# A change to a kernel

A Trainium2 kernel in raw Bass. Each change is traced through the code before it is run; then its result is given, and at the end why.

## The inputs

From the reference program:

~~~python
D_MODEL = 1024
BATCH = 1
SEQ = 256
DEPTH = 2
GRID_W = 64
CTX_LEN = 256
N_MOD = 9
D_FF = 2816
RMS_EPS = 1e-6
NEG_INF = -1e30
ROPE_THETA = 10000.0
N_MIX_GROUPS = 4
GROUP_W = D_MODEL // N_MIX_GROUPS
MIX_W = N_MIX_GROUPS * GROUP_W
MLA_HEADS = 4
MLA_NOPE = 64
MLA_ROPE = 32
MLA_V = GROUP_W // MLA_HEADS
MLA_Q_LORA = 256
MLA_KV_LORA = 128
MLA_QBLK = 128
NAT_HEADS = 4
NAT_HD = GROUP_W // NAT_HEADS
NAT_KR = 8
NAT_KC = 16
GDN_HEADS = 4
GDN_DK = 64
GDN_DV = GROUP_W // GDN_HEADS
GDN_CHUNK = 64
SSM_HEADS = 4
SSM_P = GROUP_W // SSM_HEADS
SSM_GROUPS = 2
SSM_STATE = 128
SSM_CHUNK = 128
CONV_K = 5
MLA_COLS = MLA_Q_LORA + MLA_KV_LORA + MLA_ROPE
NAT_COLS = 3 * GROUP_W
GDN_QK = GDN_HEADS * GDN_DK
GDN_QKV = 2 * GDN_QK + GDN_HEADS * GDN_DV
GDN_COLS = GDN_QKV + GROUP_W + 4 * GDN_HEADS
SSM_XBC = GROUP_W + 2 * SSM_GROUPS * SSM_STATE
SSM_COLS = GROUP_W + SSM_XBC + 2 * SSM_HEADS
IN_COLS = MLA_COLS + NAT_COLS + GDN_COLS + SSM_COLS
~~~

The reference program's inputs, by name, type and shape:

~~~text
x: float32 [1, 256, 1024]
c: float32 [1, 1024]
ctx: float32 [1, 256, 1024]
c_ctx: float32 [1024]
w_mod: float32 [2, 1024, 9216]
b_mod: float32 [2, 9216]
norm_g: float32 [2, 6, 1024]
ffn1_w1: float32 [2, 1024, 2816]
ffn1_w3: float32 [2, 1024, 2816]
ffn1_w2: float32 [2, 2816, 1024]
ffn2_w1: float32 [2, 1024, 2816]
ffn2_w3: float32 [2, 1024, 2816]
ffn2_w2: float32 [2, 2816, 1024]
w_in: float32 [2, 1024, 3256]
w_out: float32 [2, 1024, 1024]
mla_gq: float32 [2, 256]
mla_gkv: float32 [2, 128]
mla_wuq: float32 [2, 256, 384]
mla_wukv: float32 [2, 128, 512]
mla_gout: float32 [2, 256]
nat_rpb: float32 [2, 4, 15, 31]
nat_gout: float32 [2, 256]
gdn_conv_w: float32 [2, 5, 768]
gdn_a_log: float32 [2, 2, 4]
gdn_dt_bias: float32 [2, 2, 4]
gdn_gnorm: float32 [2, 64]
ssm_conv_w: float32 [2, 5, 768]
ssm_conv_b: float32 [2, 768]
ssm_a_log: float32 [2, 2, 4]
ssm_dt_bias: float32 [2, 2, 4]
ssm_d: float32 [2, 4]
ssm_gnorm: float32 [2, 256]
~~~

## The kernel

This version passes the check below. Parts that the changes do not touch are left out, as marked.

~~~python
from contextlib import ExitStack
import numpy as np
import concourse.bass as bass
from concourse import mybir
F32 = mybir.dt.float32
F32R = mybir.dt.float32r
ALU = mybir.AluOpType
ACT = mybir.ActivationFunctionType
AX = mybir.AxisListType.X
P = 128
RING = 4
SLOT = 8 * 272
# ... lines 13 to 40 left out
    first = np.clip(q - window // 2, 0, grid_w - window)
# ... lines 42 to 66 left out
def trunk(nc, out, consts, x, c, ctx, c_ctx, w_mod, b_mod, norm_g, ffn1_w1, ffn1_w3, ffn1_w2,
# ... lines 68 to 70 left out
    LAYERS, D, _ = w_in.shape
# ... lines 72 to 79 left out
    NH = 4
    ROWS, RW = 4, 64
    NT = T // P
    MLA_SCALE, NAT_SCALE, GDN_SCALE = 96 ** -0.5, 64 ** -0.5, 64 ** -0.5
    PARTS = 2
    HB = FB // PARTS
# ... lines 86 to 89 left out
    IN_WIDTH = [sum(w for _, w in ranges) for ranges in IN_PIECES]
    OUT_PIECES = D // 256
    FFN_PIECES = [(f"{way}{part}", count) for part in range(PARTS) for way, count in (("up", HB), ("down", KC))]
    MOD_PLAN = {("start", 0): 8, ("ffn0", 0): 9, ("ffn1", 0): 3, ("gap0", 0): 3, ("mix", 0): 27, ("gap1", 0): 3,
                ("gap2", 0): 3, ("gap0", 1): 3, ("mix", 1): 13}
# ... lines 95 to 118 left out
    MOD_FIRST, MOD_PIECE = {}, []
    for place, count in MOD_PLAN.items():
        MOD_FIRST[place] = len(MOD_PIECE)
# ... lines 122 to 129 left out
    with es:
# ... lines 131 to 143 left out
        gpar = sb("gpar", [P, LAYERS, 36])
# ... lines 145 to 149 left out
        epsc = sb("epsc", [P, 2])
        std = sb("std", [P, 64])
        rst = sb("rst", [P, 64])
        gates = sb("gates", [P, 12, NT, 16])
        small = sb("small", [P, 64])
        mlaw = sb("mlaw", [P, 2 * 384 + 512])
        ps = [es.enter_context(nc.psum_tensor(f"bank{b}", [P, 512], F32)) for b in range(8)]
        sems = {}
        def sem(name):
            if name not in sems:
                sems[name] = es.enter_context(nc.semaphore(name))
            return sems[name]
# ... lines 162 to 166 left out
        def view(at, *shape, parts=slice(0, P)):
            n = int(np.prod(shape))
            v = arena[parts, at:at + n]
            if len(shape) == 1:
                return v
            names = "abcd"[:len(shape)]
            return v.rearrange(f"p ({' '.join(names)}) -> p {' '.join(names)}",
                               **{k: s for k, s in zip(names, shape)})
# ... lines 175 to 187 left out
        convT = view(0, 12, T)
        zgG = view(6144, NT, 272)
        zgS = view(7232, NT, 264)
# ... lines 191 to 198 left out
        CIN = 4
# ... lines 200 to 209 left out
        AT = view(20576, 2, NT, NH * P)
# ... lines 211 to 220 left out
        k_tm = view(10336, NT, 256)
        b_tm = view(17504, NT, 256)
        v_tm = convT[:, 4:6, :].rearrange("p b (t n) -> p t b n", t=NT)
        x_tm = convT[:, 6:8, :].rearrange("p b (t n) -> p t b n", t=NT)
        o_tm = view(8288, NT, 256)
        y_tm = view(9312, NT, 256)
        sdec = view(19552, 2, NH * P)
        S_g = view(24672, 4, P)
        r_g = view(25184, 2, 256)
        vn_g = view(25696, 2, 256)
        kd_g = view(26208, 2, 256)
# ... lines 232 to 237 stand in the diff
        fin_sq = view(20576, 2, NT, 256)
        xin = view(0, NT, D)
# ... lines 240 to 255 left out
        def linked(eng, s):
            count = [0]
            def link(ins):
                count[0] += 1
                ins.then_inc(s, 1)
                eng.wait_ge(s, count[0])
            return link
# ... lines 263 to 269 left out
        row_copied, row_turned, mod_copied = sem("row_copied"), sem("row_turned"), sem("mod_copied")
# ... lines 271 to 299 left out
        def tile_of(d, n):
            return n if d == 0 else B_TILE[n]
# ... lines 302 to 312 left out
        def first_out(l):
            return 0 if l < LAYERS - 1 else CTX
# ... lines 315 to 318 left out
        def state_only(l, n):
            return n * P < first_out(l)
        def outputs_before(l, n):
            return NT * l + n - sum(state_only(l, i) for i in range(n))
        POOL_ADDS = (2, 5)
        POST_BANK, PRE_BANK = 5, 4
# ... lines 325 to 328 left out
        def halves(l, after):
            return (0, 1) if l < LAYERS - 1 or not after else (1,)
# ... lines 331 to 338 left out
        def wait_x(eng, q, m):
            if m in POOL_ADDS:
                eng.wait_ge(x_added, len(POOL_ADDS) * q + POOL_ADDS.index(m) + 1)
            else:
                eng.wait_ge(x_ready, (KC - len(POOL_ADDS)) * q + m + 1 - sum(a < m for a in POOL_ADDS))
# ... lines 344 to 346 left out
        def gap_mods(l, j):
            place = (f"gap{j}", l)
            if place not in MOD_PLAN:
                return [(None, None)] * len(GAP_BANKS)
            return [(MOD_FIRST[place] + i, ps[b]) for i, b in enumerate(GAP_BANKS)]
        def quadrants(hs):
            return slice(64 * hs[0], P)
        def ysq_of(j):
# ... lines 355 to 366 stand in the diff
        def level_mod(l, half):
            mods = mix_mods(l)[1]
            i, rest = divmod(half - 8, 8 // len(mods))
            return (mods[i], ps[i % 2]) if half >= 8 and rest == 0 and i < len(mods) else (None, None)
# ... lines 371 to 378 left out
        def _(sp):
            def piece(n, srcs):
# ... lines 381 to 386 left out
                for dst, src in srcs:
                    sp.dma_start(dst, src).then_inc(weights_landed[n % RING], 16)
# ... lines 389 to 400 left out
            def up_srcs(w1, w3, part):
                def srcs(p, n):
                    dst = ring[:, n % RING, 0:2048].rearrange("p (w k n) -> p w k n", w=2, k=KC)
# ... lines 404 to 406 left out
            def down_srcs(w2, part):
                def srcs(p, n):
                    dst = cols(n, HB, P)
# ... lines 410 to 432 left out
            for l in range(LAYERS):
# ... lines 434 to 446 left out
                for at, gp, sp_ in ((0, gdn_dt_bias, ssm_dt_bias), (16, gdn_a_log, ssm_a_log)):
                    for kind, par in enumerate((gp, sp_)):
                        dst = gpar[:, l, at:at + 16].rearrange("p (d k h) -> p d k h", d=2, k=2)[:, :, kind, :]
# ... lines 450 to 496 left out
        def _(pe):
# ... lines 498 to 515 left out
            def mod_turn(g, bank):
                pe.wait_ge(row_copied, g + 1)
                for b in range(2):
                    turned = pe.matmul(bank[:, 256 + 2 * b:258 + 2 * b], mod_row[:, b * P:(b + 1) * P],
                                       cst[:, C_SEL:C_SEL + 2], start=True, stop=True)
                turned.then_inc(row_turned, 1)
            def mod_product(g, bank, bank_free):
                n = MOD_PIECE[g]
                landed(n)
                if bank_free:
                    pe.wait_ge(mod_copied, bank_free)
                for k in range(KC):
                    at = slice(32 * (k % 4), 32 * (k % 4) + 32)
                    product = pe.matmul(bank[at, 256:512], scT[:, 2 * k:2 * k + 32], ring[:, n % RING, k * 256:(k + 1) * 256],
                                        start=k < 4, stop=k >= 4)
                product.then_inc(mods_done, 1)
            def mod_work(first, last, banks=(6,)):
                def bank(g):
                    return ps[banks[(g - first) % len(banks)]]
                for g in range(first, last):
                    mod_product(g, bank(g), g if g == first else max(g - len(banks) + 1, first))
                    if g > first and len(banks) == 2:
                        mod_turn(g - 1, bank(g - 1))
                    if g == last - 1 or len(banks) == 1:
                        mod_turn(g, bank(g))
# ... lines 541 to 894 left out
            def levels(l):
                for t in range(NT):
                    w0 = (l * NT + t) * 2
                    for s in range(NLV):
# ... lines 899 to 912 left out
                        for d in range(2):
# ... lines 914 to 916 left out
                            for h in range(NH):
                                hs = slice(h * P, (h + 1) * P)
# ... lines 919 to 923 left out
                            last.then_inc(sem("tu_ready"), 1)
                        level_mod_step(l, 2 * (NLV * t + s) + 1)
# ... lines 926 to 956 stand in the diff
                            last = pe.matmul(ps[2][:, d * 256 + h * 64:d * 256 + h * 64 + 64],
                                             UT[:, d, ts[d], h * P:(h + 1) * P],
# ... lines 959 to 967 stand in the diff
                        for h in range(NH):
# ... lines 969 to 1004 stand in the diff
                                            src[:, t, (b % 2) * P:(b % 2 + 1) * P], ident)
# ... lines 1006 to 1041 left out
            pe.wait_ge(mod_copied, MOD_PLAN["start", 0])
# ... lines 1043 to 1060 left out
        def _(act):
            meet = meeting(act)
            link = linked(act, sem("act_link"))
            A = nc.scalar.activation
            def setup():
# ... lines 1066 to 1070 left out
                for m in range(KC):
                    act.wait_ge(setup_t, 2 + m)
                    A(xT[:, m, :], ps[(2 + m) % 8][:, :], ACT.Copy).then_inc(setup_copied, 1)
# ... lines 1074 to 1077 left out
            def mod_row_out(g, bank):
                act.wait_ge(mods_done, g + 1)
                if g:
                    act.wait_ge(row_turned, g)
                A(mod_row[:, :], bank[:, 256:512], ACT.Copy).then_inc(row_copied, 1)
            def mod_column_out(g, bank):
                l, p = divmod(g, MOD_PIECES)
                act.wait_ge(row_turned, g + 1)
                A(modT[:, l, 2 * p:2 * p + 2, :], bank[:, 256:260].rearrange("p (b v) -> p b v", b=2),
                  ACT.Copy).then_inc(mod_copied, 1)
            def mod_work(first, last, banks=(6,)):
                def bank(g):
                    return ps[banks[(g - first) % len(banks)]]
                for g in range(first, last):
                    if g > first and len(banks) == 2:
                        mod_column_out(g - 1, bank(g - 1))
                    mod_row_out(g, bank(g))
                    if g == last - 1 or len(banks) == 1:
                        mod_column_out(g, bank(g))
# ... lines 1097 to 1315 left out
            def attention(l):
# ... lines 1317 to 1328 left out
                def copy(u):
# ... lines 1330 to 1333 left out
                    A(probT[:, u % 2, 0:n], ps[2 + u % 2][:, 0:n], ACT.Copy).then_inc(sem("att_turned_copied"), 1)
                def squares(u):
                    mx, t, _ = units[u]
# ... lines 1337 to 1357 left out
            def level_work(l, slot):
                if slot < 2:
                    for i in (2 * slot, 2 * slot + 1):
                        act.wait_ge(sem("kb_turned"), 4 * l + i + 1)
                        A((b_tm, b_tm, k_tm, k_tm)[i][:, :, (i % 2) * P:(i % 2 + 1) * P],
                          ps[i % 2][:, :].rearrange("p (t n) -> p t n", t=NT), ACT.Copy).then_inc(sem("kb_copied"), 1)
# ... lines 1364 to 1376 left out
            def exps(bank, dst, t, d, kind, s):
                for h in range(NH):
                    c0 = d * 8 + kind * 4 + h
                    last = A(dst[:, d, h * P:(h + 1) * P], bank[:, h * P:(h + 1) * P], ACT.Exp,
                             bias=gates[:, 1, t, c0:c0 + 1])
                last.then_inc(s, 1)
            def levels(l):
# ... lines 1384 to 1397 left out
                for t in range(NT):
                    w0 = (l * NT + t) * 2
                    for s in range(NLV):
                        c0 = w0 * NLV + 2 * s
                        for d in range(2):
                            act.wait_ge(sem("p1_ready"), c0 + d + 1)
                            A(P1[:, d, :], ps[2 + d][:, :], ACT.Copy).then_inc(sem("p1_copied"), 1)
# ... lines 1405 to 1407 left out
                        level_mod_step(l, 2 * (NLV * t + s))
                        level_mod_step(l, 2 * (NLV * t + s) + 1)
# ... lines 1410 to 1427 stand in the diff
                    at = (195, 195, 193, 194)[b]
                    A(uT[:, 4 + b, t0:T], ps[b][:, t0:T], ACT.Copy, scale=prm[:, l, at:at + 1])
            def out_proj(l, hs):
                t0 = HALF * hs[0]
                for j in range(OUT_PIECES):
                    round_piece(PIECES["out", l][j], 2048)
                    if j == 0:
                        for m in range(KC):
                            A(uh[:, m, t0:T], uT[:, m, t0:T], ACT.Copy).then_inc(uh_ready, 1)
# ... lines 1437 to 1442 left out
            def store():
                for i in range(4):
                    act.wait_ge(sem("out_turned"), i + 1)
                    A(view(i * 512, 512), ps[i][:, :], ACT.Copy).then_inc(sem("out_copied"), 1)
# ... lines 1447 to 1473 left out
        def _(dve):
            meet = meeting(dve)
            link = linked(dve, sem("dve_link"))
            V = nc.vector
            TT, STT, TS = V.tensor_tensor, V.scalar_tensor_tensor, V.tensor_scalar
            def wide(a, n):
                return a.unsqueeze(len(a.shape)).to_broadcast([*a.shape, n])
            def heads(a):
                return a.rearrange("p (h n) -> p h n", h=NH)
            def blocks(a):
                return a.rearrange("p (b n) -> p b n", b=2)
            def setup():
                V.memset(epsc[:, 0:1], EPS)
                V.memset(epsc[:, 1:2], EPS * GDN_SCALE ** -2).then_inc(sem("const_set"), 1)
                for n in range(GATE_CREDIT):
                    V.memset(small[:, 52 + n:53 + n], 0.0).then_inc(gated, 1)
                    V.memset(small[:, 54 + n:55 + n], 0.0).then_inc(hl_ready, 1)
                for n in range(Y_CREDIT):
                    V.memset(small[:, 56 + n:57 + n], 0.0).then_inc(y_copied, 1)
# ... lines 1493 to 1513 left out
            def post_gains(l, j):
                dve.wait_ge(mod_copied, MOD_PIECES * l + 12 * j + 12)
                gate = part(l, 3 * j + 2)
# ... lines 1517 to 1771 left out
            def lanes_end(l):
# ... lines 1773 to 1777 left out
                V.transpose(flat[2], flat[1]).then_inc(sem("lanes_turned"), 1)
            def attention(l):
# ... lines 1780 to 1787 left out
                def scale(u):
# ... lines 1789 to 1792 left out
                    TS(att_o[:, mx, t, h * 64:(h + 1) * 64], ps[4 + u % 2][:, 0:64],
                       small[:, 12 + u % 4:13 + u % 4], None, ALU.mult).then_inc(sem("att_out"), 1)
                for u in range(N + 2):
# ... lines 1796 to 1809 left out
                    if u >= 2 and len(steps) < 2:
                        scale(u - 2)
                lanes_end(l)
            def att_norm(l):
                ts = tiles_of(halves(l, True))
                a, n = ts[0], len(ts)
                o = att_o[:, :, a:a + n, :]
                dve.wait_ge(sem("att_std"), l + 1)
                link(V.reciprocal(rst[:, 0:8], std[:, 0:8]))
                r = rst[:, 0:8].rearrange("p (m t) -> p m t", m=2)
                for mx in range(2):
# ... lines 1821 to 1826 stand in the diff
                        c0 = w0 * NLV + 2 * s
                        for d in range(2):
                            dve.wait_ge(sem("tu_ready"), c0 + d + 1)
                            if s < NLV - 1:
                                TT(Tms[t % 2][:, d, :], Tms[t % 2][:, d, :], ps[4 + d][:, :], ALU.subtract)
                            TT(UT[:, d, t, :], UT[:, d, t, :], ps[6 + d][:, :], ALU.subtract
# ... lines 1833 to 1855 stand in the diff
                        link(last)
                    for d in range(2):
                        if n:
                            last = TT(blocks(r_g[:, d, :]), v_tm[:, ts[d]], blocks(tmp_g[:, d, :]), ALU.subtract)
# ... lines 1860 to 1866 stand in the diff
                        dve.wait_ge(sem("sdec_ready"), 2 * f + d + 1)
                        bc = ps[5][:, d * 256:(d + 1) * 256].rearrange("p (g n) -> p g n", g=2)
                        last = TT(sc_s[:, d, :].rearrange("p (g r n) -> p g r n", g=2, r=2),
                                  sdec[:, d, :].rearrange("p (g r n) -> p g r n", g=2, r=2),
                                  bc.unsqueeze(2).to_broadcast([P, 2, 2, P]), ALU.mult)
                    if outputs:
                        last.then_inc(sem("sc_ready"), 1)
                    dve.wait_ge(sem("vn_solved"), k + 1)
                    for d in range(2):
# ... lines 1876 to 1959 stand in the diff
                split_rest(PIECES["out", l][0], 2048)
# ... lines 1961 to 1965 left out
                for m in range(KC):
# ... lines 1967 to 1970 left out
                    V.tensor_copy(y, ps[Y_BANKS[m % 2]][:, t0:T]).then_inc(y_copied, 1)
# ... lines 1972 to 1976 left out
            for l in range(LAYERS):
# ... lines 1978 to 1986 left out
                scan(l)
# ... lines 1988 to 1990 left out
                ffn(l, 1, pre_halves(l, 2))
# ... lines 1992 to 1997 stand in the diff
            def heads(a):
                return a.rearrange("p (h n) -> p h n", h=NH)
            def blocks(a):
                return a.rearrange("p (b n) -> p b n", b=2)
            def split_first(n, floats, parts=(wh, wl)):
# ... lines 2003 to 2006 left out
                G.tensor_tensor(low[:, b, 0:floats], ring[:, n % RING, 0:floats],
                                high[:, b, 0:floats].bitcast(F32), ALU.subtract).then_inc(wl_ready, 1)
            def postnorm(l, j, hs):
                t0 = HALF * hs[0]
                for m in POOL_ADDS:
                    pool.wait_ge(y_scaled, KC * (3 * l + j) + m + 1)
                    x = xT[:, m, t0:T]
                    G.tensor_tensor(x, x, uT[:, m, t0:T], ALU.add).then_inc(x_added, 1)
            def low_rest(l, j, t0, u, high, low):
                for m in range(1, KC, 2):
                    pool.wait_ge(uh_ready, split_before(l, j) + m + 1)
                    G.tensor_tensor(low[:, m, t0:T], u[:, m, t0:T], high[:, m, t0:T].bitcast(F32), ALU.subtract
# ... lines 2019 to 2024 stand in the diff
                split_first(PIECES["up0", l, 0][0], 2048)
                if l:
# ... lines 2027 to 2032 left out
                G.memset(cin[:, :, :, 0:2], 0.0)
                G.memset(cin[:, :, :, 258:260], 0.0).then_inc(pads_zero, 1)
                meet()
                pool.wait_ge(sem("mla_v"), 2 * (l + 1))
                G.memset(Tms[0][:, :, :], 0.0).then_inc(sem("tm_zero"), 1)
                pool.wait_ge(sem("att_scores"), ATT_BEFORE[l] + len(att_units(l)) // 2)
                G.memset(UT[:, :, :, :], 0.0).then_inc(sem("ut_zero"), 1)
                pool.wait_ge(sem("att_turned"), ATT_BEFORE[l + 1])
                G.memset(Tms[1][:, :, :], 0.0).then_inc(sem("tm_zero"), 1)
                pool.wait_ge(sem("att_weighed"), ATT_BEFORE[l + 1])
                for t in range(NT):
                    w0 = (l * NT + t) * 2
                    if t >= 2:
                        pool.wait_ge(sem("tu_done"), (w0 - 2) * NLV)
                        G.memset(Tms[t % 2][:, :, :], 0.0).then_inc(sem("tm_zero"), 1)
                    for s in range(NLV):
                        c0 = w0 * NLV + 2 * s
                        for d in range(2):
                            if t or s:
                                pool.wait_ge(sem("p1_ready"), c0 - 2 + d + 1)
                            at = C_LEV + (d * NLV + s) * P
                            G.tensor_tensor(heads(XT[:, d, :]), heads(LT[:, d, t, :]),
# ... lines 2055 to 2086 stand in the diff
                postnorm(l, 1, post_halves(l, 1))
                prenorm(l, 2)
# ... lines 2089 to 2110 left out
~~~

## The check

Each version is built for the chip and then run in the instruction-level simulator with its race detector on. The run must end, and the outputs must be finite and agree with the reference within bounds. A version can fail by a data race, a semaphore race, a deadlock, NaN or inf, wrong values, a read of memory that it has not written, or a refusal by the build. The simulator fills memory that was never written with NaN and refuses most reads of bytes that still belong to an earlier tile.

## Change 1, to the kernel above

~~~diff
--- before.py
+++ after.py
@@ -232,6 +232,8 @@
         tmp_g = view(26720, 2, 256)
         S_s = view(27232, 2, 256)
         tmp_s = view(27744, 2, 256)
+        tmp_o = view(28288, 2, 256)
+        y_state = view(28800, 2, 256)
         sc_s = uT[:, 4:6, :]
         xdt = uT[:, 6, :].rearrange("p (d n) -> p d n", d=2)
         xdc = uT[:, 7, :].rearrange("p (d n) -> p d n", d=2)
@@ -355,12 +357,12 @@
             return silu_t[:, 0, :] if j == 1 else ul_spare
         def squares_of(j):
             return sq_in if j == 1 else sq
-        MIX_PIECES = ((9, 8, (4, 3, 3, 0)), (5, 4, (2, 2, 0, 0)))
+        MIX_PIECES = ((11, 8, 4, 4), (5, 4, 4, 0))
         def mix_mods(l):
-            (a, b, c), g = MIX_PIECES[l], MOD_FIRST["mix", l]
-            scans = [(g + a + b + sum(c[:n]), g + a + b + sum(c[:n + 1])) for n in range(NT)]
-            assert scans[-1][1] == g + MOD_PLAN["mix", l]
-            return range(g, g + a), range(g + a, g + a + b), scans
+            a, b, c, d = MIX_PIECES[l]
+            g = MOD_FIRST["mix", l]
+            assert a + b + c + d == MOD_PLAN["mix", l]
+            return range(g, g + a), range(g + a, g + a + b), range(g + a + b, g + a + b + c), (g + a + b + c, g + a + b + c + d)
         def att_mod(l, u):
             mods, every = mix_mods(l)[0], 3
             return mods[u // every] if u % every == 0 and u // every < len(mods) else None
@@ -926,31 +928,37 @@
                 level_mod_step(l, 2 * NLV * NT)
             def scan(l):
                 for n in range(NT):
-                    k = l * NT + n
+                    k, j = l * NT + n, l * (NT - 1) + n
                     ts = [tile_of(d, n) for d in range(2)]
+                    outputs, f = not state_only(l, n), outputs_before(l, n)
+                    g = mix_mods(l)[2][n]
+                    def from_state(bank, blk):
+                        for d in range(2):
+                            for i in range(2):
+                                last = pe.matmul(bank[:, (2 * d + i) * P:(2 * d + i + 1) * P],
+                                                 convT[:, blk + i, ts[d] * P:(ts[d] + 1) * P],
+                                                 S_g[:, 2 * d + i, :], start=True, stop=True)
+                        return last
                     if n:
-                        pe.wait_ge(sem("sg_ready"), k)
-                        for bank, blk in ((ps[0], 2), (ps[1], 0))[:1 if state_only(l, n) else 2]:
-                            for d in range(2):
-                                for i in range(2):
-                                    last = pe.matmul(bank[:, (2 * d + i) * P:(2 * d + i + 1) * P],
-                                                     convT[:, blk + i, ts[d] * P:(ts[d] + 1) * P],
-                                                     S_g[:, 2 * d + i, :], start=True, stop=True)
-                        last.then_inc(sem("ks_ready"), 1)
-                    outputs = not state_only(l, n)
+                        pe.wait_ge(sem("sg_ready"), j)
+                        from_state(ps[0], 2).then_inc(sem("ks_ready"), 1)
+                    if outputs and f:
+                        pe.wait_ge(sem("o_added"), f)
+                        pe.wait_ge(sem("y_taken"), f)
+                    if n and outputs:
+                        from_state(ps[1], 0)
                     if n:
-                        pe.wait_ge(sem("ss_ready"), k)
+                        pe.wait_ge(sem("ss_ready"), j)
                     if outputs:
                         for d in range(2):
                             tk = slice(ts[d] * P, (ts[d] + 1) * P)
-                            for g in range(2):
-                                last = pe.matmul(ps[5][:, (2 * d + g) * P:(2 * d + g + 1) * P],
-                                                 convT[:, 8 + g, tk], convT[:, 10 + g, tk], start=True, stop=True)
+                            for i in range(2):
+                                last = pe.matmul(ps[5][:, (2 * d + i) * P:(2 * d + i + 1) * P],
+                                                 convT[:, 8 + i, tk], convT[:, 10 + i, tk], start=True, stop=True)
                         last.then_inc(sem("bc_ready"), 1)
                         for d in range(2):
                             decays(ps[6 + d], ts[d], d, 1).then_inc(sem("sgr_ready"), 1)
-                    mods = mix_mods(l)[2][n]
-                    mod_work(*mods, banks=(4,))
+                    mod_product(g, ps[4], g)
                     pe.wait_ge(sem("r_ready"), k + 1)
                     for d in range(2):
                         for h in range(NH):
@@ -959,9 +967,9 @@
                                              r_g[:, d, h * 64:(h + 1) * 64], start=True, stop=True)
                     last.then_inc(sem("vn_solved"), 1)
                     if outputs:
-                        pe.wait_ge(sem("sc_ready"), outputs_before(l, n) + 1)
+                        pe.wait_ge(sem("sc_ready"), f + 1)
                     if n < NT - 1:
-                        pe.wait_ge(sem("xd_ready"), (NT - 1) * l + n + 1)
+                        pe.wait_ge(sem("xd_ready"), j + 1)
                     else:
                         pe.wait_ge(sem("xdt_ready"), 4 * (k + 1))
                     for d in range(2 if outputs else 0):
@@ -969,36 +977,39 @@
                             last = pe.matmul(ps[6][:, d * 256 + h * 64:d * 256 + h * 64 + 64],
                                              sc_s[:, d, h * P:(h + 1) * P], xdt[:, d, h * 64:(h + 1) * 64],
                                              start=True, stop=True)
+                    mod_turn(g, ps[4])
                     for d in range(2):
-                        for g in range(2):
-                            o = slice(d * 256 + g * P, d * 256 + (g + 1) * P)
+                        for i in range(2):
+                            o = slice(d * 256 + i * P, d * 256 + (i + 1) * P)
                             if n and outputs:
-                                last = pe.matmul(ps[7][:, o], convT[:, 10 + g, ts[d] * P:(ts[d] + 1) * P],
-                                                 S_s[:, d, g * P:(g + 1) * P], start=True, stop=True)
+                                last = pe.matmul(ps[7][:, o], convT[:, 10 + i, ts[d] * P:(ts[d] + 1) * P],
+                                                 S_s[:, d, i * P:(i + 1) * P], start=True, stop=True)
                             if n < NT - 1:
-                                last = pe.matmul(ps[5][:, o], b_tm[:, ts[d], g * P:(g + 1) * P],
-                                                 xdc[:, d, g * P:(g + 1) * P], start=True, stop=True)
+                                last = pe.matmul(ps[5][:, o], b_tm[:, ts[d], i * P:(i + 1) * P],
+                                                 xdc[:, d, i * P:(i + 1) * P], start=True, stop=True)
                     last.then_inc(sem("ys_ready"), 1)
                     pe.wait_ge(sem("vn_ready"), k + 1)
                     if n < NT - 1:
-                        pe.wait_ge(sem("kd_ready"), (NT - 1) * l + n + 1)
-                    pe.wait_ge(mod_copied, mods[1])
-                    for d in range(2):
-                        for h in range(NH):
-                            hs = slice(h * 64, (h + 1) * 64)
-                            if outputs:
+                        pe.wait_ge(sem("kd_ready"), j + 1)
+                        pe.wait_ge(mod_copied, g + 1)
+                        for d in range(2):
+                            for h in range(NH):
+                                a = 64 * (h % 2)
+                                last = pe.matmul(ps[4][a:a + 64, (2 * d + h // 2) * 64:(2 * d + h // 2 + 1) * 64],
+                                                 kd_g[:, d, h * 64:(h + 1) * 64], vn_g[:, d, h * 64:(h + 1) * 64],
+                                                 start=True, stop=True)
+                        last.then_inc(sem("kv_ready"), 1)
+                    if outputs:
+                        for d in range(2):
+                            for h in range(NH):
                                 last = pe.matmul(ps[3][:, d * 256 + h * 64:d * 256 + h * 64 + 64],
-                                                 AT[:, d, ts[d], h * P:(h + 1) * P], vn_g[:, d, hs],
+                                                 AT[:, d, ts[d], h * P:(h + 1) * P], vn_g[:, d, h * 64:(h + 1) * 64],
                                                  start=True, stop=True)
-                            at = 64 * (h % 2)
-                            if n < NT - 1:
-                                last = pe.matmul(ps[4][at:at + 64, (2 * d + h // 2) * 64:(2 * d + h // 2 + 1) * 64],
-                                                 kd_g[:, d, hs], vn_g[:, d, hs], start=True, stop=True)
-                    last.then_inc(sem("og_ready"), 1)
+                        last.then_inc(sem("og_ready"), 1)
             def scan_out(l):
-                pe.wait_ge(sem("ss_ready"), NT * (l + 1))
-                pe.wait_ge(sem("sg_ready"), NT * (l + 1))
-                pe.wait_ge(sem("scan_normed"), l + 1)
+                mod_work(*mix_mods(l)[3], banks=(0, 2))
+                pe.wait_ge(mod_copied, mix_mods(l)[3][1])
+                pe.wait_ge(sem("scan_normed"), outputs_before(l, NT) // 2)
                 for b, src in enumerate((o_tm, o_tm, y_tm, y_tm)):
                     for t in tiles_of(halves(l, True)):
                         last = pe.transpose(ps[b][:, t * P:(t + 1) * P],
@@ -1410,18 +1421,29 @@
                 level_mod_step(l, 2 * NLV * NT)
             def scan(l):
                 for n in range(NT):
-                    k = outputs_before(l, n)
+                    k, g = outputs_before(l, n), mix_mods(l)[2][n]
                     for d in range(0 if state_only(l, n) else 2):
                         act.wait_ge(sem("sgr_ready"), 2 * k + d + 1)
-                        if n:
+                        if k:
                             act.wait_ge(sem("sc_ready"), k)
                         exps(ps[6 + d], sdec, tile_of(d, n), d, 1, sem("sdec_ready"))
-                    mods = mix_mods(l)[2][n]
-                    mod_work(*mods, banks=(4,))
-                act.wait_ge(sem("scan_sums"), l + 1)
-                A(std[:, 0:16], small[:, 32:48], ACT.Sqrt, bias=epsc[:, 0:1], scale=1.0 / 64)
-                A(std[:, 16:24], small[:, 48:56], ACT.Sqrt, bias=epsc[:, 0:1], scale=1.0 / 128
-                  ).then_inc(sem("scan_std"), 1)
+                    mod_row_out(g, ps[4])
+                    mod_column_out(g, ps[4])
+                    if not state_only(l, n):
+                        act.wait_ge(sem("ys_ready"), NT * l + n + 1)
+                        if k:
+                            act.wait_ge(sem("y_added"), 2 * k)
+                        if n:
+                            A(y_state[:, :, :], ps[7][:, :].rearrange("p (d n) -> p d n", d=2), ACT.Copy)
+                        A(tmp_s[:, :, :], ps[6][:, :].rearrange("p (d n) -> p d n", d=2), ACT.Copy
+                          ).then_inc(sem("y_taken"), 1)
+                mod_work(*mix_mods(l)[3], banks=(0, 2))
+                for i, h in enumerate(halves(l, True)):
+                    act.wait_ge(sem("scan_sums"), outputs_before(l, 0) // 2 + i + 1)
+                    o, y = slice(2 * NH * h, 2 * NH * h + 2 * NH), slice(16 + 4 * h, 20 + 4 * h)
+                    A(std[:, o], small[:, 32 + o.start:32 + o.stop], ACT.Sqrt, bias=epsc[:, 0:1], scale=1.0 / 64)
+                    A(std[:, y], small[:, 32 + y.start:32 + y.stop], ACT.Sqrt, bias=epsc[:, 0:1], scale=1.0 / 128
+                      ).then_inc(sem("scan_std"), 1)
                 t0 = HALF * halves(l, True)[0]
                 for b in range(4):
                     act.wait_ge(sem("scan_feature_major"), 4 * l + b + 1)
@@ -1821,6 +1843,7 @@
                     last = TT(o[:, mx], o[:, mx], wide(r[:, mx, a:a + n], 256), ALU.mult)
                 last.then_inc(sem("att_normed"), 1)
             def levels(l):
+                state_decays(l)
                 for t in range(NT):
                     w0 = (l * NT + t) * 2
                     for s in range(NLV):
@@ -1833,23 +1856,25 @@
                                ).then_inc(sem("tu_done"), 1)
                         if t == 0 and s == 0:
                             att_norm(l)
-            def scan(l):
-                gl = std[:, 32:48].rearrange("p (t d h) -> p t d h", t=NT, d=2)
-                link(V.memset(S_g[:, :, :], 0.0))
+            gl = std[:, 32:48].rearrange("p (t d h) -> p t d h", t=NT, d=2)
+            def state_decays(l):
                 for par in range(2):
                     at = slice(64 * par, 64 * par + 64)
-                    for n in range(NT):
+                    for n in range(NT - 1):
                         for d in range(2):
                             src = gates[at, 4, tile_of(d, n), d * 8:d * 8 + 4].rearrange("p (h r) -> p h r", r=2)
                             last = V.tensor_copy(gl[at, n, d, :], src[:, :, par])
                 link(last)
+            def scan(l):
+                V.memset(S_g[:, :, :], 0.0)
                 for n in range(NT):
-                    k = l * NT + n
+                    k, j = l * NT + n, l * (NT - 1) + n
                     ts = [tile_of(d, n) for d in range(2)]
+                    outputs, f = not state_only(l, n), outputs_before(l, n)
                     def gate(i, d, kind):
                         return gates[:, i, ts[d], d * 8 + kind * 4:d * 8 + kind * 4 + 4]
                     if n:
-                        dve.wait_ge(sem("ks_ready"), l * (NT - 1) + n)
+                        dve.wait_ge(sem("ks_ready"), j)
                         for d in range(2):
                             last = TT(heads(tmp_g[:, d, :]), heads(ps[0][:, d * 256:d * 256 + 256]),
                                       wide(gate(2, d, 0), 64), ALU.mult)
@@ -1860,7 +1885,8 @@
                         else:
                             last = V.tensor_copy(blocks(r_g[:, d, :]), v_tm[:, ts[d]])
                     last.then_inc(sem("r_ready"), 1)
-                    outputs, f = not state_only(l, n), outputs_before(l, n)
+                    if n == NT - 1 and len(halves(l, True)) == 2:
+                        finish_sums(l, 0)
                     if outputs:
                         dve.wait_ge(sem("bc_ready"), f + 1)
                     for d in range(2 if outputs else 0):
@@ -1876,84 +1902,90 @@
                         last = TT(heads(vn_g[:, d, :]), heads(ps[2][:, d * 256:d * 256 + 256]),
                                   wide(gates[:, 7, ts[d], d * 4:d * 4 + 4], 64), ALU.mult)
                     last.then_inc(sem("vn_ready"), 1)
-                    dve.wait_ge(sem("ys_ready"), k + 1)
-                    st = ps[5][:, :].rearrange("p (d n) -> p d n", d=2)
-                    if n == NT - 1:
-                        pass
-                    elif n:
-                        for d in range(2):
-                            last = TT(heads(S_s[:, d, :]), heads(S_s[:, d, :]), wide(gate(4, d, 1), 64), ALU.mult)
-                        link(last)
-                        last = TT(S_s[:, :, :], S_s[:, :, :], st, ALU.add)
-                    else:
-                        last = V.tensor_copy(S_s[:, :, :], st)
-                    if not outputs:
+                    if n < NT - 1:
+                        sg = ps[4][:, 0:256].rearrange("p (d n) -> p d n", d=4)
+                        own = [(S_g[64 * r:64 * r + 64, :, 64 * r:64 * r + 64], slice(64 * r, 64 * r + 64))
+                               for r in range(2)]
+                        if n:
+                            for s_own, at in own:
+                                TT(s_own, s_own, wide(std[at, 32 + 4 * n:36 + 4 * n], 64), ALU.mult
+                                   ).then_inc(sem("sg_decayed"), 1)
+                        dve.wait_ge(sem("ys_ready"), k + 1)
+                        if n:
+                            for d in range(2):
+                                last = TT(heads(S_s[:, d, :]), heads(S_s[:, d, :]), wide(gate(4, d, 1), 64), ALU.mult)
+                            link(last)
+                        st = ps[5][:, :].rearrange("p (d n) -> p d n", d=2)
+                        if n:
+                            last = TT(S_s[:, :, :], S_s[:, :, :], st, ALU.add)
+                        else:
+                            last = V.tensor_copy(S_s[:, :, :], st)
                         last.then_inc(sem("ss_ready"), 1)
-                    else:
-                        if n < NT - 1:
-                            link(last)
-                        add_out(n, ts, y_tm, ps[7], ps[6], tmp_s, [gate(2, d, 1) for d in range(2)], sem("ss_ready"))
-                    dve.wait_ge(sem("og_ready"), k + 1)
-                    sg = ps[4][:, 0:256].rearrange("p (d n) -> p d n", d=4)
-                    own = [(S_g[64 * r:64 * r + 64, :, 64 * r:64 * r + 64], slice(64 * r, 64 * r + 64))
-                           for r in range(2)]
-                    if n == NT - 1:
-                        pass
-                    elif n:
+                        if n:
+                            dve.wait_ge(sem("sg_decayed"), 2 * (l * (NT - 2) + n))
+                        dve.wait_ge(sem("kv_ready"), j + 1)
                         for s_own, at in own:
-                            last = TT(s_own, s_own, wide(std[at, 32 + 4 * n:36 + 4 * n], 64), ALU.mult)
-                        link(last)
-                        for s_own, at in own:
-                            last = TT(s_own, s_own, sg[at], ALU.add)
-                    else:
-                        for s_own, at in own:
-                            last = V.tensor_copy(s_own, sg[at])
-                    if not outputs:
+                            if n:
+                                last = TT(s_own, s_own, sg[at], ALU.add)
+                            else:
+                                last = V.tensor_copy(s_own, sg[at])
                         last.then_inc(sem("sg_ready"), 1)
-                    else:
-                        add_out(n, ts, o_tm, ps[1], ps[3], tmp_g, [gate(2, d, 0) for d in range(2)],
-                                sem("sg_ready"))
-                t0 = first_out(l) // P
-                nt = NT - t0
-                o, y, sq_o, sq_y = o_tm[:, t0:NT, :], y_tm[:, t0:NT, :], fin_sq[:, 0, t0:NT, :], fin_sq[:, 1, t0:NT, :]
-                for b in range(2):
-                    last = TT(sq_y[:, :, b * P:(b + 1) * P].rearrange("p t (h n) -> p t h n", h=2),
-                              x_tm[:, t0:NT, b].rearrange("p t (h n) -> p t h n", h=2),
-                              wide(gpar[:, l, 32 + 2 * b:34 + 2 * b], 64).unsqueeze(1).to_broadcast([P, nt, 2, 64]),
-                              ALU.mult)
-                link(last)
-                link(TT(y, y, sq_y, ALU.add))
-                link(TT(y, y, zgS[:, t0:NT, 0:256], ALU.mult))
-                TT(sq_o, o, o, ALU.mult)
+                    elif len(halves(l, True)) == 2:
+                        finish_scale(l, 0)
+                    if outputs:
+                        dve.wait_ge(sem("og_ready"), f + 1)
+                        add_out(n, ts, [gate(2, d, 0) for d in range(2)])
+                        if n % 2:
+                            dve.wait_ge(sem("o_added"), f + 1)
+                finish_sums(l, 1)
+                finish_scale(l, 1)
+            def finish_parts(h):
+                t = slice(2 * h, 2 * h + 2)
+                return o_tm[:, t, :], y_tm[:, t, :], fin_sq[:, 0, t, :], fin_sq[:, 1, t, :]
+            def finish_sums(l, h):
+                o, y, sq_o, sq_y = finish_parts(h)
+                i = outputs_before(l, 0) // 2 + h - halves(l, True)[0]
+                link(TT(sq_o, o, o, ALU.mult))
+                V.tensor_reduce(small[:, 32 + 2 * NH * h:32 + 2 * NH * h + 2 * NH].rearrange("p (t h) -> p t h", t=2),
+                                sq_o.rearrange("p t (h n) -> p t h n", h=NH), AX, ALU.add)
+                dve.wait_ge(sem("y_gated"), i + 1)
                 link(TT(sq_y, y, y, ALU.mult))
-                V.tensor_reduce(small[:, 32 + NH * t0:48].rearrange("p (t h) -> p t h", t=nt),
-                                sq_o.rearrange("p t (h n) -> p t h n", h=NH), AX, ALU.add)
-                V.tensor_reduce(small[:, 48 + 2 * t0:56].rearrange("p (t g) -> p t g", t=nt),
+                V.tensor_reduce(small[:, 48 + 4 * h:52 + 4 * h].rearrange("p (t g) -> p t g", t=2),
                                 sq_y.rearrange("p t (g n) -> p t g n", g=2), AX, ALU.add
                                 ).then_inc(sem("scan_sums"), 1)
-                dve.wait_ge(sem("scan_std"), l + 1)
-                link(V.reciprocal(rst[:, 0:24], std[:, 0:24]))
+                TT(o, o, zgG[:, 2 * h:2 * h + 2, 0:256], ALU.mult)
+            def finish_scale(l, h):
+                o, y, _, _ = finish_parts(h)
+                i = outputs_before(l, 0) // 2 + h - halves(l, True)[0]
+                dve.wait_ge(sem("scan_std"), i + 1)
+                ro, ry = slice(2 * NH * h, 2 * NH * h + 2 * NH), slice(16 + 4 * h, 20 + 4 * h)
+                V.reciprocal(rst[:, ro], std[:, ro])
+                link(V.reciprocal(rst[:, ry], std[:, ry]))
                 o4 = o.rearrange("p t (h n) -> p t h n", h=NH)
-                link(TT(o4, o4, wide(rst[:, NH * t0:16].rearrange("p (t h) -> p t h", t=nt), 64), ALU.mult))
-                TT(o, o, zgG[:, t0:NT, 0:256], ALU.mult)
+                TT(o4, o4, wide(rst[:, ro].rearrange("p (t h) -> p t h", t=2), 64), ALU.mult)
                 y4 = y.rearrange("p t (g n) -> p t g n", g=2)
-                TT(y4, y4, wide(rst[:, 16 + 2 * t0:24].rearrange("p (t g) -> p t g", t=nt), P), ALU.mult
+                TT(y4, y4, wide(rst[:, ry].rearrange("p (t g) -> p t g", t=2), P), ALU.mult
                    ).then_inc(sem("scan_normed"), 1)
-            def add_out(n, ts, out_tm, from_state, within, tmp, egc, done):
+            def add_out(n, ts, egc):
                 for d in range(2):
-                    o = slice(d * 256, d * 256 + 256)
-                    first = n % 2 == 0
-                    dst = out_tm[:, ts[d], :]
                     if n:
-                        link(TT(heads(tmp[:, d, :]), heads(from_state[:, o]), wide(egc[d], 64), ALU.mult))
-                        if first:
-                            last = TT(dst, tmp[:, d, :], within[:, o], ALU.add)
-                        else:
-                            link(TT(tmp[:, d, :], tmp[:, d, :], within[:, o], ALU.add))
-                            last = TT(dst, dst, tmp[:, d, :], ALU.add)
+                        last = TT(heads(tmp_o[:, d, :]), heads(ps[1][:, d * 256:d * 256 + 256]), wide(egc[d], 64),
+                                  ALU.mult)
+                if n:
+                    link(last)
+                for d in range(2):
+                    within, dst = ps[3][:, d * 256:d * 256 + 256], o_tm[:, ts[d], :]
+                    if not n:
+                        last = V.tensor_copy(dst, within)
+                    elif n % 2 == 0:
+                        last = TT(dst, tmp_o[:, d, :], within, ALU.add)
                     else:
-                        last = V.tensor_copy(dst, within[:, o])
-                last.then_inc(done, 1)
+                        last = TT(tmp_o[:, d, :], tmp_o[:, d, :], within, ALU.add)
+                if n % 2:
+                    link(last)
+                    for d in range(2):
+                        last = TT(o_tm[:, ts[d], :], o_tm[:, ts[d], :], tmp_o[:, d, :], ALU.add)
+                last.then_inc(sem("o_added"), 1)
             def out_proj(l, hs):
                 t0 = HALF * hs[0]
                 q = 3 * l + 1
@@ -1992,6 +2024,7 @@
         @block.gpsimd
         def _(pool):
             meet = meeting(pool)
+            link = linked(pool, sem("pool_link"))
             G = nc.gpsimd
             def wide(a, n):
                 return a.unsqueeze(len(a.shape)).to_broadcast([*a.shape, n])
@@ -2019,6 +2052,72 @@
                                     ).then_inc(ul_pool, 1)
             def prenorm(l, j):
                 low_rest(l, j, HALF * pre_halves(l, j)[0], *((u_in, uTh, ul_in) if j == 1 else (uT, uh, ul)))
+            def scan(l):
+                for n in range(NT):
+                    k, j = l * NT + n, l * (NT - 1) + n
+                    if n:
+                        pool.wait_ge(sem("ys_ready"), k)
+                        if not state_only(l, n - 1):
+                            add_y(l, n - 1)
+                    for d in range(2):
+                        t = tile_of(d, n)
+                        for b in range(2):
+                            G.tensor_tensor(xdt[:, d, b * P:(b + 1) * P].rearrange("p (h n) -> p h n", h=2),
+                                            x_tm[:, t, b].rearrange("p (h n) -> p h n", h=2),
+                                            wide(gates[:, 6, t, d * 8 + 4 + 2 * b:d * 8 + 6 + 2 * b], 64), ALU.mult
+                                            ).then_inc(sem("xdt_ready"), 1)
+                        pool.wait_ge(sem("xdt_ready"), 4 * k + 2 * d + 2)
+                        if n == NT - 1:
+                            continue
+                        last = G.tensor_tensor(heads(xdc[:, d, :]), heads(xdt[:, d, :]),
+                                               wide(gates[:, 3, t, d * 8 + 4:d * 8 + 8], 64), ALU.mult)
+                    if n < NT - 1:
+                        last.then_inc(sem("xd_ready"), 1)
+                        if n:
+                            pool.wait_ge(sem("kv_ready"), j)
+                        for d in range(2):
+                            t = tile_of(d, n)
+                            last = G.tensor_tensor(heads(kd_g[:, d, :]), heads(k_tm[:, t, :]),
+                                                   wide(gates[:, 3, t, d * 8:d * 8 + 4], 64), ALU.mult)
+                        last.then_inc(sem("kd_ready"), 1)
+                    if n == 0:
+                        skip_y(l)
+                    if n == 2 and len(halves(l, True)) == 2:
+                        gate_y(0)
+                pool.wait_ge(sem("ys_ready"), NT * (l + 1))
+                add_y(l, NT - 1)
+                gate_y(1)
+            def skip_y(l):
+                t0 = first_out(l) // P
+                for b in range(2):
+                    last = G.tensor_tensor(
+                        y_tm[:, t0:NT, b * P:(b + 1) * P].rearrange("p t (h n) -> p t h n", h=2),
+                        x_tm[:, t0:NT, b].rearrange("p t (h n) -> p t h n", h=2),
+                        wide(gpar[:, l, 32 + 2 * b:34 + 2 * b], 64).unsqueeze(1).to_broadcast([P, NT - t0, 2, 64]),
+                        ALU.mult)
+                link(last)
+            def add_y(l, n):
+                ts, f = [tile_of(d, n) for d in range(2)], outputs_before(l, n)
+                pool.wait_ge(sem("y_taken"), f + 1)
+                for d in range(2 if n else 0):
+                    last = G.tensor_tensor(heads(y_state[:, d, :]), heads(y_state[:, d, :]),
+                                           wide(gates[:, 2, ts[d], d * 8 + 4:d * 8 + 8], 64), ALU.mult)
+                for d in range(2):
+                    y = y_tm[:, ts[d], :]
+                    last = G.tensor_tensor(y, y, tmp_s[:, d, :], ALU.add)
+                last.then_inc(sem("y_added"), 1)
+                pool.wait_ge(sem("y_added"), 2 * f + 1)
+                for d in range(2 if n else 0):
+                    y = y_tm[:, ts[d], :]
+                    last = G.tensor_tensor(y, y, y_state[:, d, :], ALU.add)
+                if n:
+                    last.then_inc(sem("y_added"), 1)
+                    pool.wait_ge(sem("y_added"), 2 * f + 2)
+                else:
+                    G.memset(small[:, 59:60], 0.0).then_inc(sem("y_added"), 1)
+            def gate_y(h):
+                y = y_tm[:, 2 * h:2 * h + 2, :]
+                G.tensor_tensor(y, y, zgS[:, 2 * h:2 * h + 2, 0:256], ALU.mult).then_inc(sem("y_gated"), 1)
             G.memset(scT[:, :], 0.0).then_inc(sem("sc_zero"), 1)
             meet()
             for l in range(LAYERS):
@@ -2055,32 +2154,7 @@
                                             cst[:, at:at + P].unsqueeze(1).to_broadcast([P, NH, P]), ALU.mult
                                             ).then_inc(sem("xt_ready"), 1)
                 meet()
-                for n in range(NT):
-                    k = l * NT + n
-                    if n:
-                        pool.wait_ge(sem("ys_ready"), k)
-                    for d in range(2):
-                        t = tile_of(d, n)
-                        for b in range(2):
-                            G.tensor_tensor(xdt[:, d, b * P:(b + 1) * P].rearrange("p (h n) -> p h n", h=2),
-                                            x_tm[:, t, b].rearrange("p (h n) -> p h n", h=2),
-                                            wide(gates[:, 6, t, d * 8 + 4 + 2 * b:d * 8 + 6 + 2 * b], 64), ALU.mult
-                                            ).then_inc(sem("xdt_ready"), 1)
-                        pool.wait_ge(sem("xdt_ready"), 4 * k + 2 * d + 2)
-                        if n == NT - 1:
-                            continue
-                        last = G.tensor_tensor(heads(xdc[:, d, :]), heads(xdt[:, d, :]),
-                                               wide(gates[:, 3, t, d * 8 + 4:d * 8 + 8], 64), ALU.mult)
-                    if n < NT - 1:
-                        last.then_inc(sem("xd_ready"), 1)
-                    if n:
-                        pool.wait_ge(sem("og_ready"), k)
-                    for d in range(2 if n < NT - 1 else 0):
-                        t = tile_of(d, n)
-                        last = G.tensor_tensor(heads(kd_g[:, d, :]), heads(k_tm[:, t, :]),
-                                               wide(gates[:, 3, t, d * 8:d * 8 + 4], 64), ALU.mult)
-                    if n < NT - 1:
-                        last.then_inc(sem("kd_ready"), 1)
+                scan(l)
                 meet()
                 low_rest(l, "out", HALF * post_halves(l, 1)[0], uT, uh, ul)
                 split_first(PIECES["up0", l, 1][0], 2048)
~~~

### Trace

1. Hunks in order.
   - Views: adds `tmp_o` (28288..28800) and `y_state` (28800..29312).
   - `MIX_PIECES`: regroups the modulation pieces as attention, levels, one per scan step, and a tail.
   - PE `scan`: helper `from_state`; new waits `o_added` and `y_taken`; `kv_ready` split from `og_ready`; `mod_product` and `mod_turn` on bank 4.
   - PE `scan_out`: tail pieces on banks 0 and 2.
   - ACT `scan`: copies banks 7 and 6 to `y_state` and `tmp_s`; roots per half.
   - DVE: `state_decays` moves into `levels`; new `sg_decayed`; finish work per half; `add_out` for o only.
   - Pool: a `link`, and `scan` with `skip_y`, `add_y`, `gate_y`.

2. Views. `tmp_s` is 27744..28256, so neither new view meets a printed view. The arena's width and the views in left-out lines are not shown, and nothing is concluded from them. Both new views are written before they are read: `tmp_o` by the `if n` multiplies, `y_state` by ACT whenever `n` is nonzero and the step is not state-only.

3. Piece counts. Layer 0: 11+8+4+4=27. Layer 1: 5+4+4+0=13. Both match `MOD_PLAN`. With `every = 3`, the eleventh attention piece falls at u=30. The attention loop that serves it is left out. Two mixers, four heads and four tiles would give 32 units. The third range has four entries, so `[n]` is legal.

4. Output counts. Layer 0 has f=0,1,2,3. Layer 1 has n=0,1 state-only, then f=4,5, with a total of 6. `j` is n in layer 0 and 3+n in layer 1. `sg_ready`, `ss_ready` and `kv_ready` are each raised three times a layer. PE waits at n=3 for 3, then 6, which agree. DVE waits `kv_ready` j+1: 1,2,3, then 4,5,6. Pool waits j at n=1,2, the preceding product. `og_ready` now rises only for outputs, and DVE waits f+1.

5. Bank 4. Does a product for n+1 meet DVE's read of `sg`? PE first waits `sg_ready` j, raised by the last read of `sg`. Does kv meet ACT's column copy? `pe.wait_ge(mod_copied, g + 1)` stands before it. At n=3 there is no kv, and the tail uses banks 0 and 2 after waiting for `mod_copied` at its first index.

6. Banks 0 and 2 in the tail. DVE's last read of bank 2 precedes `vn_ready` for n=3, which PE has awaited; its last read of bank 0 precedes `r_ready`. For pieces g0..g0+3, product g0+2 waits for `mod_copied` g0+1, so bank 0's column has left. The transposes then wait for all mod copies.

7. Banks 1 and 3. At n=1 PE waits `o_added` 1 before `from_state(ps[1], 0)`. That semaphore is raised by the last instruction of `add_out`, after both banks were read. Layer 1 n=2 waits for 4, layer 0's total. DVE reads bank 1 only after `og_ready`, which is later on PE's ordered queue.

8. Banks 5, 6 and 7. Next `decays` wait `y_taken` f, raised by ACT's last copy (bank 6, after bank 7). The y products wait `sc_ready`, which follows both `sdec_ready` increments, so the exps have finished reading 6 and 7. Bank 5's state product also waits `sc_ready` when bc was there, and the next bc waits `ss_ready`. ACT waits `ys_ready` 4l+n+1, and PE raises it every step. No collision is left.

9. `S_g`. Can the early decay overwrite what PE reads? It comes after `vn_solved` k+1, while both `from_state` calls are earlier PE matmuls, and the Trainium skill (TensorE) has matmuls completing in program order. `sg_decayed`: two increments at n=1,2. Waits are 2,4, then 2·(2+1)=6 and 8. The unlinked memset precedes `r_ready`, and DVE's later `vn_solved` wait depends on that, so n=0's copies follow it. `S_s` is decayed only after `ys_ready`, with a link before the add.

10. `fin_sq` over `AT`. AT direction 0, tile t, is 20576+512t. Half 0 writes squares at 20576..21088 (tile 0) and 21600..22112 (tile 2) while n=3 is under way. Does PE still read tile 2? DVE waited `og_ready` 3 at n=2, so that read is over. n=3 needs tile 3, 22112..22624, untouched until half 1, after `og_ready` 4. The overlap does no harm.

11. Pool's y. `skip_y` is linked. Layer 0, n=0 output: the add raises `y_added` to 1, the wait is 1, and the memset makes 2. At n=1: the scaling, the first add (3), wait 3, the second add (4), wait 4. These waits also cover reads across Q7 cores. ACT waits 2k before reusing `tmp_s` and `y_state`: 2, 4, 6, then 8 and 10. `xdt` is overwritten only after `ys_ready`. Pool touches no PSUM; the helper views are fp32 SBUF.

12. o sums. The even step writes tiles n and B_TILE[n]; the odd step adds. `link(last)` precedes the reads of `tmp_o`, and the n%2 wait on `o_added` precedes `finish_sums`. Multiplying by `zgG` before the reciprocal commutes up to rounding, and the squares are taken from ungated o. y squares follow `y_gated`, so the gated y is used as before.

13. Is there a cycle at layer 0, n=3? DVE waits `y_gated` 1, which Pool raises at its n=2. Then `sc_ready` and `vn_ready` go out before `finish_scale(l, 0)` waits `scan_std` 1. ACT needs `ys_ready` 4 and `y_added` 6 (Pool's n=3 start), then the tail pieces, for which PE needs only `vn_ready` 4. ACT reaches `scan_sums` 1 and raises `scan_std`. DVE goes on to `add_out`, and `y_gated` 2 needs `y_taken` 4, already given. In layer 1, i=2: `y_gated`, `scan_sums`, `scan_std` and `scan_normed` reach 3. No cycle.

14. `vn_g` and `kd_g`. DVE rewrites `vn_g` only after the next `vn_solved`, which lies behind og on PE. `kd_g` is rewritten after `kv_ready`, the last reader. Both close.

15. `state_decays` at the head of `levels`. It reads `gates[:, 4]`, where formerly the read came after a meeting. Pool's printed segment shows no `meet()` between attention and levels, so a producer later than the `meet()` before them must be ordered by explicit waits or a drain. Who writes slot 4, and does anything after `lanes_end` do so? Those lines are left out. It stays an open risk, not a finding. Its destination, `std` 32:44, avoids the printed uses 0:24, and n=3 is never read.

16. Weighing: counts, banks, overlays and the closing cycle hold in the printed lines. The riskiest new printed access is `fin_sq` over live `AT`, closed by `dve.wait_ge(sem("og_ready"), f + 1)` at n=2. The early read of `gates[:, 4]` could be a data race if its producer is not ordered, and u=30 rests on hidden lines. A pass is the forecast.

Verdict before the run: it passes the check (chance of passing: 70 in 100).

### Result

The version passed the check. It also gave the right result on a Trainium2 chip.

## Why change 1 passed

A near version was refused by the build:

~~~text
ValueError: I-19348 (InstTensorTensor): ins[1], tensor 'bank6', is in PSUM, which the Pool engine (nc.gpsimd) cannot read or write, and the compiler refuses it. Issue this instruction on nc.vector or nc.scalar, or give it a tensor in SBUF
  line 2015, in trunk: @block.gpsimd
  line 2144, in _: scan(l)
  line 2052, in scan: add_y(l, n - 1)
  line 2097, in add_y: last = G.tensor_tensor(y, y, ps[6][:, d * 256:d * 256 + 256], ALU.add)
~~~

From that version to this one:

~~~diff
--- before.py
+++ after.py
@@ -234,4 +234,5 @@
         tmp_s = view(27744, 2, 256)
         tmp_o = view(28288, 2, 256)
+        y_state = view(28800, 2, 256)
         sc_s = uT[:, 4:6, :]
         xdt = uT[:, 6, :].rearrange("p (d n) -> p d n", d=2)
@@ -944,5 +945,5 @@
                     if outputs and f:
                         pe.wait_ge(sem("o_added"), f)
-                        pe.wait_ge(sem("y_added"), f)
+                        pe.wait_ge(sem("y_taken"), f)
                     if n and outputs:
                         from_state(ps[1], 0)
@@ -1009,5 +1010,5 @@
                 mod_work(*mix_mods(l)[3], banks=(0, 2))
                 pe.wait_ge(mod_copied, mix_mods(l)[3][1])
-                pe.wait_ge(sem("scan_normed"), outputs_before(l + 1, 0) // 2)
+                pe.wait_ge(sem("scan_normed"), outputs_before(l, NT) // 2)
                 for b, src in enumerate((o_tm, o_tm, y_tm, y_tm)):
                     for t in tiles_of(halves(l, True)):
@@ -1429,4 +1430,12 @@
                     mod_row_out(g, ps[4])
                     mod_column_out(g, ps[4])
+                    if not state_only(l, n):
+                        act.wait_ge(sem("ys_ready"), NT * l + n + 1)
+                        if k:
+                            act.wait_ge(sem("y_added"), 2 * k)
+                        if n:
+                            A(y_state[:, :, :], ps[7][:, :].rearrange("p (d n) -> p d n", d=2), ACT.Copy)
+                        A(tmp_s[:, :, :], ps[6][:, :].rearrange("p (d n) -> p d n", d=2), ACT.Copy
+                          ).then_inc(sem("y_taken"), 1)
                 mod_work(*mix_mods(l)[3], banks=(0, 2))
                 for i, h in enumerate(halves(l, True)):
@@ -2089,18 +2098,22 @@
                 link(last)
             def add_y(l, n):
-                ts = [tile_of(d, n) for d in range(2)]
+                ts, f = [tile_of(d, n) for d in range(2)], outputs_before(l, n)
+                pool.wait_ge(sem("y_taken"), f + 1)
                 for d in range(2 if n else 0):
-                    last = G.tensor_tensor(heads(tmp_s[:, d, :]), heads(ps[7][:, d * 256:d * 256 + 256]),
+                    last = G.tensor_tensor(heads(y_state[:, d, :]), heads(y_state[:, d, :]),
                                            wide(gates[:, 2, ts[d], d * 8 + 4:d * 8 + 8], 64), ALU.mult)
                 for d in range(2):
                     y = y_tm[:, ts[d], :]
-                    last = G.tensor_tensor(y, y, ps[6][:, d * 256:d * 256 + 256], ALU.add)
+                    last = G.tensor_tensor(y, y, tmp_s[:, d, :], ALU.add)
                 last.then_inc(sem("y_added"), 1)
-                pool.wait_ge(sem("y_added"), outputs_before(l, n) + 1)
+                pool.wait_ge(sem("y_added"), 2 * f + 1)
                 for d in range(2 if n else 0):
                     y = y_tm[:, ts[d], :]
-                    last = G.tensor_tensor(y, y, tmp_s[:, d, :], ALU.add)
+                    last = G.tensor_tensor(y, y, y_state[:, d, :], ALU.add)
                 if n:
-                    link(last)
+                    last.then_inc(sem("y_added"), 1)
+                    pool.wait_ge(sem("y_added"), 2 * f + 2)
+                else:
+                    G.memset(small[:, 59:60], 0.0).then_inc(sem("y_added"), 1)
             def gate_y(h):
                 y = y_tm[:, 2 * h:2 * h + 2, :]
~~~

The change moves the running y sum to Pool while its terms still come from PE in banks 6 and 7. The rule is that a Pool instruction may not have a PSUM operand; both the message and the Trainium skill's PSUM page state it.

The near version broke it in `G.tensor_tensor(y, y, ps[6][:, d * 256:d * 256 + 256], ALU.add)`, whose `ins[1]` is `bank6`. The multiply above it, reading `ps[7]`, has the same fault, though the message names only the add.

Here ACT copies both banks out, to `y_state` and `tmp_s`, and raises `y_taken`. Pool reads only those after `pool.wait_ge(sem("y_taken"), f + 1)`.

The detour needs ordering in both directions. PE waits `y_taken` f before rewriting banks 6 and 7. ACT waits `y_added` 2k before refilling the SBUF views, and Pool raises that semaphore twice per output, using a memset at n=0. Layer 0 gives 8, and layer 1 needs 8 and 10.

The near version's `scan_normed` wait of `outputs_before(l + 1, 0) // 2` is 4 in layer 1, against three increments in all. It would likely hang there; not run. This version waits 3.

The trace in hindsight. The forecast was right. Step 11 decided it: Pool touches no PSUM, and `y_added` counts 2, 4, 6, 8, 10 recount correctly. Step 8 closed the bank side through `y_taken`, and step 13 closed `scan_normed` at 3. Step 3's 32 attention units and step 15's producer of `gates[:, 4]` rested on left-out lines, and step 12 used `B_TILE`, whose values are not printed. The simulator pass answers these doubts for the checker: all pieces were served, no race was reported and the arena was wide enough. The chip run gave the right result but does not by itself prove the ordering of the early gate read.

To carry over. When work on a PSUM result moves to Pool, check that every operand is an SBUF copy. Then count the semaphores both ways: copy done before Pool reads and before PE rewrites the bank, Pool done before the copy is refilled.
